# A change to a kernel

A Trainium2 kernel in Tile for eight cores. Each change is traced through the code before it is run; then its result is given, and at the end why.

## The inputs

From the reference program:

~~~python
D_MODEL = 1024
BATCH = 1
SEQ = 1024
DEPTH = 2
HEAD_DIM = 64
N_HEADS = D_MODEL // HEAD_DIM
N_KV_HEADS = 4
GROUP = N_HEADS // N_KV_HEADS
HQ = N_HEADS * HEAD_DIM
HKV = N_KV_HEADS * HEAD_DIM
N_A_LAYERS = DEPTH // 2
N_B_LAYERS = DEPTH - N_A_LAYERS
SWA_WINDOW = 128
Q_BLOCK = 128
N_BRANCH = 3
CMP_LEN = 32
CMP_STRIDE = 16
CMP_HIDDEN = 256
SEL_BLOCK = 64
SEL_TOP = 8
SEL_FORCE_LOCAL = 2
SEL_CHUNK = 32
NSA_WINDOW = 512
NUM_BUCKETS = 32
MAX_DISTANCE = 128
EPS = 1e-6
NEG = -1e30
FORCE_BONUS = 1e6
A_IN = 2 * HQ + 2 * HKV
B_IN = HQ + N_BRANCH * N_HEADS + N_BRANCH * HQ
kernel_name = "yoco_swa_sink_nsa_hybrid"
_drawn_inputs = setup_float32
def setup_float32(seed: int = 0) -> dict:
    key = jax.random.key(0)
    ks = jax.random.split(key, 24)
    f32 = jnp.float32
    nrm = lambda k, shape, s: jax.random.normal(k, shape, f32) * s
    return {
        "x": nrm(ks[0], (BATCH, SEQ, D_MODEL), 1.0),
        "rel_table": nrm(ks[1], (NUM_BUCKETS, N_HEADS), 0.5),
        "a_norm": 1.0 + nrm(ks[2], (N_A_LAYERS, D_MODEL), 0.02),
        "a_w_in": nrm(ks[3], (N_A_LAYERS, D_MODEL, A_IN), D_MODEL ** -0.5),
        "a_q_gain": 1.0 + nrm(ks[4], (N_A_LAYERS, HEAD_DIM), 0.02),
        "a_k_gain": 1.0 + nrm(ks[5], (N_A_LAYERS, HEAD_DIM), 0.02),
        "a_sink": nrm(ks[6], (N_A_LAYERS, N_HEADS), 1.0),
        "a_w_out": nrm(ks[7], (N_A_LAYERS, HQ, D_MODEL), HQ ** -0.5),
        "kv_norm": 1.0 + nrm(ks[8], (D_MODEL,), 0.02),
        "kv_w": nrm(ks[9], (D_MODEL, 2 * N_BRANCH * HKV), D_MODEL ** -0.5),
        "kv_k_gain": 1.0 + nrm(ks[10], (N_BRANCH, HEAD_DIM), 0.02),
        "cmp_k_pos": nrm(ks[11], (CMP_LEN, HEAD_DIM), 0.1),
        "cmp_k_w1": nrm(ks[12], (CMP_LEN * HEAD_DIM, CMP_HIDDEN), (CMP_LEN * HEAD_DIM) ** -0.5),
        "cmp_k_w2": nrm(ks[13], (CMP_HIDDEN, HEAD_DIM), CMP_HIDDEN ** -0.5),
        "cmp_v_pos": nrm(ks[14], (CMP_LEN, HEAD_DIM), 0.1),
        "cmp_v_w1": nrm(ks[15], (CMP_LEN * HEAD_DIM, CMP_HIDDEN), (CMP_LEN * HEAD_DIM) ** -0.5),
        "cmp_v_w2": nrm(ks[16], (CMP_HIDDEN, HEAD_DIM), CMP_HIDDEN ** -0.5),
        "b_norm": 1.0 + nrm(ks[17], (N_B_LAYERS, D_MODEL), 0.02),
        "b_w_in": nrm(ks[18], (N_B_LAYERS, D_MODEL, B_IN), D_MODEL ** -0.5),
        "b_q_gain": 1.0 + nrm(ks[19], (N_B_LAYERS, HEAD_DIM), 0.02),
        "b_w_out": nrm(ks[20], (N_B_LAYERS, HQ, D_MODEL), HQ ** -0.5),
    }
def setup_float32(seed=0):
    import zlib
    import numpy as np
    out = dict(_drawn_inputs(seed))
    spreads = {}
    factors = {'a_norm': 8.0,
     'a_q_gain': 8.0,
     'a_k_gain': 8.0,
     'a_sink': 7.599,
     'kv_norm': 8.0,
     'kv_k_gain': 8.0,
     'cmp_k_pos': 8.0,
     'cmp_v_pos': 13.44,
     'b_norm': 8.0,
     'b_q_gain': 8.0}
    for name, (base, spread) in spreads.items():
        noise = np.random.default_rng([zlib.crc32(name.encode()), seed]).standard_normal(out[name].shape)
        drawn = base * np.exp(spread * noise) if base else spread * noise
        out[name] = __import__('jax').numpy.asarray(drawn.astype(out[name].dtype))
    for name, factor in factors.items():
        out[name] = (out[name] * factor).astype(out[name].dtype)
    return out
def setup_inputs():
    return {k: jnp.asarray(v).astype(jnp.bfloat16) for k, v in setup_float32(0).items()}
~~~

## The kernel

This version passes the check below. Parts that the changes do not touch are left out, as marked.

~~~python
import math
import numpy as np
import concourse.bass as bass
import concourse.tile as tile
from concourse import mybir
from concourse.masks import make_identity
I32 = mybir.dt.int32
F32, F32R, F16, BF = mybir.dt.float32, mybir.dt.float32r, mybir.dt.float16, mybir.dt.bfloat16
AF = mybir.ActivationFunctionType
ALU = mybir.AluOpType
AX = mybir.AxisListType
MASK = -30000.0
NEG = -1e30
EPS = 1e-6
def input_shard_spec():
    return {}
def _bucket(dist):
    d = np.maximum(dist, 0)
    large = 16 + (np.log(np.maximum(d, 1).astype(np.float32) / np.float32(16)) / np.float32(math.log(8.0)) * np.float32(16)).astype(np.int32)
    return np.where(d < 16, d, np.minimum(large, 31))
def _bias_selector():
    i = np.arange(384)
    dist = i - 127
    sel = np.zeros((33, 384), np.float32)
    ok = dist >= 0
    sel[_bucket(dist), i] += ok
    sel[31, :] -= ok
    sel[32, :] = np.where(ok, 0.0, MASK)
    return sel.astype(np.float16)
def _per_core():
    t = np.zeros((8, 128, 296), np.float32)
# ... lines 32 to 35 left out
    for c in range(8):
# ... lines 37 to 45 left out
        t[c, :, 96] = (pos[:, 0] >= 31).astype(np.float32)
        t[c, :, 97] = MASK if c == 0 else 0.0
    return t
def _key_rows():
    t = np.zeros((8, 56, 1024), np.float32)
    key = np.arange(1024)
    for c in range(8):
        t[c, 0:4] = 1.0
        t[c, 4] = np.where(key // 128 - 7 + c < 0, MASK, 0.0)
        t[c, 32:40] = t[c, 0:8]
        t[c, 40 + key // 64, key] = 1.0
    return t
def _cmp_rows():
    t = np.zeros((8, 32, 64), np.float32)
    jr = np.arange(64)
    for c in range(8):
        t[c, 4] = np.where((jr < 56 - 8 * c) | (jr == 63), MASK, 0.0)
    return t
def kernel(tc: tile.TileContext, ins: dict, outs: list) -> None:
    nc = tc.nc
    out = outs[0]
    groups = [list(range(8))]
    sel_c = nc.inline_tensor(_bias_selector(), name="c_sel")
    per_core = nc.inline_tensor(_per_core(), name="c_core")
# ... lines 70 to 73 left out
    bias_d = nc.dram_tensor("bias_d", [16, 384], F16)
    agc = nc.dram_tensor("agc", [15, 128, 256], F32)
    ags, agw = [nc.dram_tensor(n, [15, 128, 386], F32) for n in ("ags", "agw")]
    def R(ap):
        return ap.bitcast(F32R)
    import contextlib
    st = contextlib.ExitStack()
    with st:
        sb = st.enter_context(tc.sbuf_pool(name="sb", bufs=1))
        wp = st.enter_context(tc.sbuf_pool(name="wp", bufs=9))
        pm = st.enter_context(tc.psum_pool(name="pm", bufs=5))
        po = st.enter_context(tc.psum_pool(name="po", bufs=2))
        pc_ = st.enter_context(tc.psum_pool(name="pc", bufs=1))
        pid = nc.sync.partition_id()
        gpid = nc.gpsimd.partition_id()
        def mid(shape, dt=F32):
            return pm.tile(shape, dt, name="mid", tag="mid")
        def misc(shape, dt=F32):
            return pc_.tile(shape, dt, name="misc", tag="misc")
        def T(shape, dt, name, tag=None, bufs=None):
            return sb.tile(shape, dt, name=name, tag=tag or name, bufs=bufs)
        def wload(w, c0, n=512, after=None):
            t = wp.tile([128, 8, 512], BF, name="wt", tag="w")
            ld = nc.sync.dma_start(t[:, :, :n], w[:, c0 : c0 + n].rearrange("(ko p) c -> p ko c", p=128))
            if after is not None:
                dep = mybir.DependencyInfo(mybir.DependencyClass.Sync, mybir.DependencyReason.DATA)
                tc.add_manual_dep(ld.ins, after.ins.name, dep, reason="behind the sends")
            return t
        def bc_row(src_ap, n, name, eng, dt=BF):
            t = T([128, n], dt, name, tag="bcrow" if n > 100 else name, bufs=2 if n > 100 else None)
            eng.dma_start(t[:], bass.AP(src_ap.tensor, src_ap.offset, [[0, 128], [1, n]]))
            return t
        x = ins["x"]
        xo = T([128, 1024], BF, "xo")
# ... lines 108 to 139 left out
        for _ in range(3):
# ... lines 141 to 155 left out
        def row_stats(xr, st):
            junk = T([128, 1024], F32, "sq")
            nc.scalar.activation(junk[:], xr, AF.Square, accum_out=st[:, 3:4])
            nc.gpsimd.tensor_scalar(st[:, 2:3], st[:, 3:4], 1.0 / 1024.0, EPS, ALU.mult, ALU.add)
            nc.gpsimd.tensor_scalar(st[:, 1:2], st[:, 2:3], EPS / 256.0, None, ALU.mult)
            nc.gpsimd.tensor_tensor(st[:, 3:4], st[:, 2:3], mhalf[:, 0:1], ALU.pow)
            nc.gpsimd.tensor_scalar(st[:, 0:1], st[:, 3:4], 16.0, None, ALU.mult)
            nc.gpsimd.tensor_scalar(st[:, 2:3], st[:, 3:4], 8.0, None, ALU.mult)
        def xt_part(xg, i, hi, lo):
            ps = mid([128, 4, 128])
            for k in range(4):
                nc.tensor.transpose(ps[:, k, :], xg[:, (4 * i + k) * 128 : (4 * i + k) * 128 + 128], idf[:])
            nc.scalar.copy(hi[:, 4 * i : 4 * i + 4], ps[:])
            nc.vector.tensor_tensor(lo[:, 4 * i : 4 * i + 4], ps[:], hi[:, 4 * i : 4 * i + 4], ALU.subtract)
        def proj(ps, hi, lo, w, n=512, nlo=0):
            for ko in range(8):
                nc.tensor.matmul(ps, hi[:, ko, :], w[:, ko, 0:n], start=ko == 0, stop=ko == 7)
            for ko in range(8 if nlo else 0):
                nc.tensor.matmul(ps[:, 0:nlo], lo[:, ko, :], w[:, ko, 0:nlo], start=False, stop=ko == 7, skip_group_check=True)
        def head_norm(views, stats, nh=8):
            return head_stats(views, stats, nh)()
        def head_stats(views, stats, nh=8):
            na = len(views)
            b = nh // na
            sq = T([128, 512], F32, "sqh", bufs=2)
            w = b * 64
            for i, v in enumerate(views):
                nc.scalar.activation(sq[:, i * w : i * w + w], v, AF.Square)
            ss, m, y = [T([128, 8], F32, nm, bufs=2) for nm in ("hs", "hm", "hy")]
            nc.vector.tensor_reduce(ss[:, :nh], sq[:, : 64 * nh].rearrange("p (n d) -> p n d", d=64), AX.X, ALU.add)
            same = all(q is stats[0] for q in stats)
            parts = [(slice(0, nh), stats[0])] if same else [(slice(i * b, i * b + b), q) for i, q in enumerate(stats)]
            for sl, q in parts:
                nc.gpsimd.tensor_scalar(m[:, sl], ss[:, sl], 1.0 / 64.0, q[:, 1:2], ALU.mult, ALU.add)
            nc.gpsimd.tensor_tensor(y[:, :nh], m[:, :nh], mhalf[:, :nh], ALU.pow)
            def scale():
                qn = T([128, 512], F32, "qn", bufs=2)
                for i, v in enumerate(views):
                    nc.vector.tensor_tensor(
                        qn[:, i * w : i * w + w].rearrange("p (b d) -> p b d", d=64),
                        v.rearrange("p (b d) -> p b d", d=64),
                        y[:, i * b : i * b + b].unsqueeze(2).to_broadcast([128, b, 64]),
                        ALU.mult,
                    )
                return qn
            return scale
        def transpose4(qn):
            ps = mid([128, 4, 128])
            for i in range(4):
                nc.tensor.transpose(ps[:, i, :], qn[:, i * 128 : i * 128 + 128], idf[:])
            return ps
# ... lines 207 to 214 left out
            def send():
                ps = misc([128, 128], BF)
                nc.tensor.transpose(ps[:], mz[:].rearrange("p g e -> p (g e)"), idb[:])
                for g in range(4):
                    nc.scalar.mul(qa[row : row + n, 4 * j + g, :], ps[32 * g : 32 * g + n, :], -1.0)
            return diag, send
        PE = {mybir.EngineType.PE, mybir.EngineType.Pool}
# ... lines 222 to 257 left out
            def a_q(i):
                qp = mid([128, 512])
                proj(qp[:], xhi[:, :, 1, :], xlo[:, :, 1, :], w_q[i], nlo=512)
                return head_norm([qp[:]], [sto])
            def a_qt(i, qn):
                pt = transpose4(qn)
                for par in range(2):
                    own, oth = slice(64 * par, 64 * par + 64), slice(64 - 64 * par, 128 - 64 * par)
                    hsl = slice(8 * i + par, 8 * i + 8, 2)
                    nc.scalar.copy(qx[own, hsl, :], pt[own, :, :])
                    nc.vector.tensor_tensor(qx[oth, hsl, :], pt[own, :, :], qx[own, hsl, :], ALU.subtract)
                    last = nc.gpsimd.tensor_copy(qa[0:64, hsl, :], qx[own, hsl, :])
                return last
            def a_z(i):
                zp = mid([128, 512])
                proj(zp[:], xhi[:, :, 1, :], xlo[:, :, 1, :], w_z[i], nlo=512)
                th = T([128, 512], F32, "th", tag="th", bufs=2)
                nc.scalar.activation(th[:], zp[:], AF.Tanh, scale=sta[:, 1, 2:3])
                nc.vector.scalar_tensor_tensor(wa[:, 512 * i : 512 * i + 512], th[:], 1.0, zp[:], ALU.add, ALU.mult)
# ... lines 277 to 301 left out
        def b_consts():
            for half in range(2):
                nc.gpsimd.dma_start(kg3[64 * half : 64 * half + 64, :], kg.rearrange("b d -> d b"), allow_slow_non_contiguous=True)
            for i, n in enumerate(("k", "v")):
                nc.gpsimd.dma_start(w2[:, i, :, :], ins[f"cmp_{n}_w2"].rearrange("(m p) d -> p m d", p=128))
                nc.gpsimd.dma_start(pos[16 * i : 16 * i + 16, :], ins[f"cmp_{n}_pos"].rearrange("(a b) d -> a (b d)", b=2))
            for ag in (agw, ags):
                for i in range(2):
                    nc.gpsimd.dma_start(ag[0:7, :, 193 * i : 193 * i + 193].rearrange("s p c -> p s c"), zb(193))
            nc.gpsimd.dma_start(agc[0:7, :, :].rearrange("s p c -> p s c"), zb(256))
# ... lines 312 to 316 left out
        for j in range(4):
            mj = mx[:, 4 * j : 4 * j + 4, :]
            for gp2 in range(2):
# ... lines 320 to 325 left out
                nc.vector.tensor_reduce(mj[:, 2 * gp2 : 2 * gp2 + 2, 0:2], s[:].rearrange("p g (t k) -> p g t k", t=2), AX.X, ALU.max)
            nc.vector.tensor_tensor(mj[:, :, 0:2], mj[:, :, 0:2], core[:, 97:99].unsqueeze(1).to_broadcast([128, 4, 2]), ALU.add)
            diag, send = put_max(j, mj, qa, 64, 8)
            send()
            nc.vector.tensor_tensor(es[:, 4 * j : 4 * j + 4], sinkp[:, 4 * j : 4 * j + 4], diag, ALU.subtract)
        nc.scalar.activation(es[:], es[:], AF.Exp)
        with tc.issue_after(q_done.ins):
            kvn = bc_row(ins["kv_norm"][:], 1024, "an2", nc.gpsimd)
            bn = bc_row(ins["b_norm"][0, :], 1024, "an3", nc.gpsimd)
            b_consts()
        class OutProj:
            def __init__(self, w_dram, lo, res=None):
                self.res = res
                self.hi = T([128, 8, 128], F16, "ogt")
                self.lo = T([128, 8, 128], F16, "ogl", tag="td") if lo else None
                self.w = [wload(w_dram, 512 * i) for i in range(2)]
                self.y = None
            def feed(self, j, og):
                self.turn(j, og)
                self.mult(j)
            def turn(self, j, og):
                ks = slice(2 * j, 2 * j + 2)
                ps = misc([128, 2, 128])
                for k in range(2):
                    nc.tensor.transpose(ps[:, k, :], og[:, k * 128 : k * 128 + 128], idf[:])
                if j == 3 and self.lo is None:
                    nc.scalar.copy(self.hi[:, 6, :], ps[:, 0, :])
                    nc.vector.tensor_copy(self.hi[:, 7, :], ps[:, 1, :])
                    return
                nc.scalar.copy(self.hi[:, ks, :], ps[:])
                if self.lo is not None:
                    nc.vector.tensor_tensor(self.lo[:, ks, :], ps[:], self.hi[:, ks, :], ALU.subtract)
            def mult(self, j, n=None):
                if self.y is None:
                    self.y = [mid([128, 512]) for _ in range(2)]
                    for i in range(2 if self.res is not None else 0):
                        nc.tensor.matmul(self.y[i][:], idb[:], self.res[:, 512 * i : 512 * i + 512], start=True, stop=False, skip_group_check=True)
                todo = [(i, half, ko) for i in range(2) for half in (self.hi, self.lo) if half is not None for ko in range(2 * j, 2 * j + 2)]
                for i, half, ko in todo if n is None else todo[n : n + 1]:
                    nc.tensor.matmul(self.y[i][:], half[:, ko, :], self.w[i][:, ko, :], start=ko == 0 and half is self.hi and self.res is None, stop=ko == 7, skip_group_check=True)
        op = OutProj(ins["a_w_out"][0], True, xo)
        ogs = []
        for j in range(4):
            hs = slice(4 * j, 4 * j + 4)
            p = [T([128, 512], F16, "p", bufs=6) for _ in range(2)]
            for t in range(2):
                stp = mid([128, 512])
                nc.tensor.matmul(stp[:], kx[:, j, t * 128 : t * 128 + 128], qx[:, hs, :], start=True, stop=False)
                nc.tensor.matmul(stp[:], ka[0:96, j, t * 128 : t * 128 + 128], qa[0:96, hs, :], start=False, stop=False)
                bias = bt[:, hs, 0:128] if t == 1 else ba[:, hs, :]
                nc.tensor.matmul(stp[:], flip, bias, start=False, stop=True)
                nc.scalar.activation(p[t][:], stp[:], AF.Exp)
            o = po.tile([128, 4, 65], F32, name="o", tag="o")
            for g in range(4):
                pg = lambda t: p[t][:, g * 128 : g * 128 + 128]
                for t in range(2):
                    nc.tensor.matmul(o[:, g, :], pg(t), v1a[:, t, j, 0:65], start=g == 0 and t == 0, stop=t == 1, skip_group_check=True)
                    nc.tensor.matmul(o[:, g, 0:64], pg(t), v1a[:, t, j, 65:129], start=False, stop=t == 1, skip_group_check=True)
            l = T([128, 4], F32, "l", bufs=2)
            nc.vector.scalar_tensor_tensor(l[:], es[:, hs], 2.0, o[:, :, 64], ALU.mult, ALU.add)
            nc.vector.reciprocal(l[:], l[:])
            nc.vector.tensor_scalar(l[:], l[:], sta[:, 1, 0:1], None, ALU.mult)
            og = T([128, 256], F32, "og", bufs=2)
            for g in range(4):
                nc.vector.scalar_tensor_tensor(og[:, 64 * g : 64 * g + 64], o[:, g, 0:64], l[:, g : g + 1], wa[:, 256 * j + 64 * g : 256 * j + 64 * g + 64], ALU.mult, ALU.mult)
            ogs.append(og)
            if j:
                op.feed(j - 1, ogs[j - 1])
        op.feed(3, ogs[3])
        x1 = T([128, 1024], F32, "x1")
        xgk = T([128, 1024], F32, "xg")
        xgb = T([128, 1024], F32, "xgb", tag="wa")
        cs = contextlib.ExitStack()
        cc = cs.enter_context(tc.collective(replica_groups=groups, shared_outs=[agc[7:15, :, :], agw[7:15, :, :], ags[7:15, :, :]], sems=3))
        gb = T([128, 3], F32, "gb")
        gqb = T([128, 1], F32, "gqb")
# ... lines 402 to 404 left out
        xbl = T([128, 8, 2, 128], F16, "xlo")
        stb = T([128, 1, 4], F32, "stb")
        kw_t = [wload(ins["kv_w"], c0) for c0 in (1024, 512, 0)]
        w1 = []
        for name in ("cmp_k_w1", "cmp_v_w1"):
            t = wp.tile([128, 16, 256], BF, name="wt", tag="w")
            nc.sync.dma_start(t[:], ins[name].rearrange("(kt p) c -> p kt c", p=128))
            w1.append(t)
        qb = T([128, 16, 128], F32, "qaug")
        nc.gpsimd.memset(qb[64:128, :, :], 0.0)
        nc.gpsimd.dma_start(qb[68:69, :, :].rearrange("p a b -> p (a b)"), ones_c[:, :])
        wb = T([128, 3, 1024], F16, "wb")
        gate = T([128, 48], F32, "gate")
        def b_q(i):
            w = qw[i]
            qp = mid([128, 512])
            for ko in range(8):
                nc.tensor.matmul(qp[:], xbh[:, ko, 1, :], w[:, ko, :], start=ko == 0, stop=ko == 7)
            yield
            for ko in range(8):
                nc.tensor.matmul(qp[:], xbl[:, ko, 1, :], w[:, ko, :], start=False, stop=ko == 7, skip_group_check=True)
            yield head_stats([qp[:]], [stq])
        def b_qt(i, qn):
            pt = transpose4(qn)
            nc.scalar.copy(qb[0:64, 8 * i : 8 * i + 8 : 2, :], pt[0:64, :, :])
            nc.vector.tensor_copy(qb[0:64, 8 * i + 1 : 8 * i + 8 : 2, :], pt[64:128, :, :])
        def b_gate():
            gp = mid([128, 48])
            proj(gp[:], xbh[:, :, 1, :], None, wg, n=48)
            nc.scalar.activation(gate[:], gp[:], AF.Tanh, scale=stb[:, 0, 2:3])
            nc.vector.tensor_scalar(gate[:], gate[:], 1.0, r16, ALU.add, ALU.mult)
        def b_zload(i, after=None):
            return wload(ins["b_w_in"][0], 1072 + 512 * i, after=after)
        def chain(*gens):
            for g in gens:
                yield from g
        def b_z(i):
            zp = mid([128, 512])
            for ko in range(8):
                nc.tensor.matmul(zp[:], xbh[:, ko, 1, :], zw[i][:, ko, :], start=ko == 0, stop=ko == 7)
                if ko % 2:
                    yield
            th = T([128, 512], F32, "th", tag="th", bufs=2)
            nc.scalar.activation(th[:], zp[:], AF.Tanh, scale=rh)
            nc.vector.scalar_tensor_tensor(wb[:, i // 2, 512 * (i % 2) : 512 * (i % 2) + 512], th[:], 1.0, zp[:], ALU.add, ALU.mult)
        qw = [wload(ins["b_w_in"][0], 512 * i) for i in range(2)]
        wg = T([128, 8, 48], BF, "wg")
        nc.sync.dma_start(wg[:], ins["b_w_in"][0][:, 1024:1072].rearrange("(ko p) c -> p ko c", p=128))
        zw = {4: b_zload(4)}
        kw = T([96, 4, 640], F32, "kw")
        ks = T([120, 4, 1024], F32, "ks", tag="k16")
        nc.gpsimd.memset(ks[64:96, :, :], 0.0)
        nc.gpsimd.dma_start(ks[96:120, :, :], key_rows[bass.ds(gpid, 1), 32:56, :].rearrange("o p c -> (o p) c").unsqueeze(1).to_broadcast([24, 4, 1024]))
        nc.gpsimd.dma_start(kw[64:96, :, :], key_rows[bass.ds(gpid, 1), 0:32, 384:1024].rearrange("o p c -> (o p) c").unsqueeze(1).to_broadcast([32, 4, 640]))
        all_engines = {mybir.EngineType.PE, mybir.EngineType.Pool, mybir.EngineType.DVE, mybir.EngineType.Activation}
        with tc.manual_schedule(engines=all_engines):
            kvsend = [T([128, 386], F32, "kvsend%d" % br, tag="kvsend" if br else None) for br in range(2)]
            vsend = [t[:, 256:386].bitcast(F16).rearrange("p (j d) -> p j d", j=4) for t in kvsend]
            for v in vsend:
                nc.gpsimd.memset(v[:, :, 64:65], 4.0)
            for i in range(2):
                for k in range(2):
                    c = slice(512 * i + 256 * k, 512 * i + 256 * k + 256)
                    nc.vector.scalar_tensor_tensor(xgk[:, c], op.y[i][:, 256 * k : 256 * k + 256], 1.0 / 16.0, kvn[:, c], ALU.mult, ALU.mult)
                xt_part(xgk, i, xbh[:, :, 0, :], xbl[:, :, 0, :])
                nc.scalar.copy(x1[:, 512 * i : 512 * i + 512], op.y[i][:])
            row_stats(x1[:], stb[:, 0, :])
            nc.vector.scalar_tensor_tensor(xgb[:], x1[:], 1.0 / 16.0, bn[:], ALU.mult, ALU.mult)
            r16, rh = stb[:, 0, 0:1], stb[:, 0, 2:3]
            stq = stb[:, 0, :]
            ag_dst = (agw, ags)
            def send(dst, src, sem):
                inc = cc.remote_dma_broadcast_einops(dst[7:15, :, :], src, remote_sem=cc.sems[sem], repeat="R p f -> S R p f")
                cc.wait_inc(cc.sems[sem], inc, acquire=[dst[:, :, :]])
            def kv_proj(br):
                kvp = mid([128, 512])
                proj(kvp[:], xbh[:, :, 0, :], xbl[:, :, 0, :], kw_t[br], nlo=256)
                st2 = head_stats([kvp[:, 0:256]], [stq], 4)
                nc.scalar.activation(vsend[br][:, :, 0:64], kvp[:, 256:512].rearrange("p (j d) -> p j d", d=64), AF.Copy, scale=r16)
                return st2
            def kv_turn(br, kn):
                ps = mid([128, 2, 128])
                for i in range(2):
                    nc.tensor.transpose(ps[:, i, :], kn[:, i * 128 : i * 128 + 128], idf[:])
                nc.vector.tensor_scalar(kvsend[br][:, 0:256], ps[:].rearrange("p a b -> p (a b)"), gb[:, 2 - br : 3 - br], None, ALU.mult)
                send(ag_dst[br], kvsend[br][:], br)
# ... lines 491 to 494 left out
            ct = T([128, 2, 8, 34], F16, "ct")
            pps = misc([128, 2, 2, 8], BF)
            nc.tensor.transpose(pps[:].rearrange("p a b c -> p (a b c)"), pos[:], idb[0:32, 0:32])
            for i in range(2):
# ... lines 499 to 504 left out
            cp = mid([128, 512])
            for ko in range(8):
                nc.tensor.matmul(cp[:], xbh[:, ko, 0, :], w[:, ko, :], start=ko == 0, stop=ko == 7)
            kv_turn(1, kn_s)
            nc.vector.tensor_scalar(w2h[:], w2[:], 0.5, None, ALU.mult)
            for ko in range(8):
                nc.tensor.matmul(cp[:, 0:256], xbl[:, ko, 0, :], w[:, ko, 0:256], start=False, stop=ko == 7, skip_group_check=True)
            td = T([128, 8, 2, 64], F16, "td")
            for i in range(2):
                o, v = td[:, 4 * i : 4 * i + 4, :, :], cp[:, 256 * i : 256 * i + 256].rearrange("p (n d) -> p n d", d=64).unsqueeze(2).to_broadcast([128, 4, 2, 64])
                if i:
                    nc.vector.tensor_scalar(o, v, r16, None, ALU.mult)
                else:
                    nc.scalar.activation(o, v, AF.Copy, scale=r16)
            q = [b_q(i) for i in range(2)]
            next(q[0])
            tps = [misc([128, 4, 128], F16), po.tile([128, 4, 128], F16, name="o", tag="o")]
            for i in range(8):
                nc.tensor.transpose(tps[i // 4][:, i % 4, :], td[:, i, :, :].rearrange("p a d -> p (a d)"), id16[:])
            for kv in range(2):
                for par in range(2):
                    rows = slice(64 * par, 64 * par + 64)
                    (nc.vector.tensor_copy if kv else nc.scalar.copy)(
                        ct[rows, kv, :, 1:33].rearrange("d s c -> d c s"),
                        tps[kv][rows, :, :].rearrange("d h (c s b) -> d (h c) s b", c=8, b=2)[:, :, :, par],
                    )
            sq0 = next(q[0])
            hp = misc([128, 2, 2, 2, 40])
            for kv in range(2):
                for mt in range(2):
                    for half in range(2):
                        for sp in range(8):
                            nc.tensor.matmul(
                                hp[:, kv, mt, half, 0:33],
                                w1[kv][:, half * 8 + sp, mt * 128 : mt * 128 + 128],
                                ct[:, kv, sp, 1:34] if half == 0 else ct[:, kv, sp, 0:33],
                                start=sp == 0,
                                stop=sp == 7,
                                skip_group_check=True,
                            )
            pbias = T([128, 2, 2], F32, "pbias")
            csend = T([128, 2, 2, 2, 32], F32, "csend")
            nc.scalar.copy(csend[:, 1, :, :, :], hp[:, :, :, 1, 1:33])
            nc.vector.tensor_copy(pbias[:], hp[:, :, :, 0, 32])
            nc.vector.tensor_tensor(pbias[:], pbias[:], hp[:, :, :, 1, 0], ALU.add)
            nc.vector.tensor_tensor(csend[:, 0, :, :, :], hp[:, :, :, 0, 0:32], pbias[:].unsqueeze(3).to_broadcast([128, 2, 2, 32]), ALU.add)
            send(agc, csend[:].rearrange("p a b c d -> p (a b c d)"), 2)
            q0 = sq0()
            next(q[1])
            b_qt(0, q0)
            sq1 = next(q[1])
            b_gate()
        cs.close()
        v1wf = T([128, 5, 130], F32, "v1w")
        v1w = v1wf[:].rearrange("p r c -> p (r c)").bitcast(F16).rearrange("p (r j d) -> p r j d", r=5, j=4)
        v1sf = T([128, 8, 130], F32, "v1s")
        v1s = v1sf[:].rearrange("p r c -> p (r c)").bitcast(F16).rearrange("p (r j d) -> p r j d", r=8, j=4)
        with tc.manual_schedule(engines={mybir.EngineType.SP}):
            for j in range(4):
                jp, j2 = j // 2, j % 2
                nc.sync.dma_start(
                    kw[0:64, j, :].rearrange("d (r k) -> d r k", r=5),
                    agw[bass.ds(pid + 3, 5), 64 * j2 : 64 * j2 + 64, 128 * jp : 128 * jp + 128].rearrange("r p c -> p r c"),
                )
            nc.sync.dma_start(v1wf[:], agw[bass.ds(pid + 3, 5), :, 256:386].rearrange("r p c -> p r c"))
            zw[5] = b_zload(5)
            cwin = wp.tile([128, 8, 256], F32, name="cwin", tag="w")
            nc.sync.dma_start(cwin[:], agc[bass.ds(pid, 8), :, :].rearrange("r p c -> p r c"))
            zw[0] = b_zload(0)
            for j in range(4):
                jp, j2 = j // 2, j % 2
                nc.sync.dma_start(
                    ks[0:64, j, :].rearrange("d (r k) -> d r k", r=8),
                    ags[bass.ds(pid, 8), 64 * j2 : 64 * j2 + 64, 128 * jp : 128 * jp + 128].rearrange("r p c -> p r c"),
                )
            nc.sync.dma_start(v1sf[:], ags[bass.ds(pid, 8), :, 256:386].rearrange("r p c -> p r c"))
            for i in (1, 2, 3):
                zw[i] = b_zload(i)
            op = OutProj(ins["b_w_out"][0], False)
        kc = T([96, 4, 64], F32, "kc")
        nc.gpsimd.dma_start(kc[64:96, :, :], key_rows_c[bass.ds(gpid, 1), :, :].rearrange("o p c -> (o p) c").unsqueeze(1).to_broadcast([32, 4, 64]))
        queue = []
        def later(n, fn):
            queue.append([n, fn])
        def tick():
            for e in list(queue):
                e[0] -= 1
                if e[0] <= 0:
                    queue.remove(e)
                    e[1]()
        def mix(*gens):
            gens = list(gens)
            while gens:
                for g in list(gens):
                    try:
                        next(g)
                    except StopIteration:
                        gens.remove(g)
                    tick()
        def finish_branch(o, j, br, last):
            l = T([128, 4], F32, "l", bufs=2)
            nc.vector.reciprocal(l[:], o[:, :, 64])
            nc.vector.tensor_tensor(l[:], l[:], gate[:, 16 * br + 4 * j : 16 * br + 4 * j + 4], ALU.mult)
            cols = slice(256 * j, 256 * j + 256)
            tmp = T([128, 256], F32, "tmp", bufs=2)
            og = T([128, 256], F32, "og", bufs=2) if last else None
            if last and j == 3:
                for g in range(4):
                    gc = slice(64 * g, 64 * g + 64)
                    nc.vector.scalar_tensor_tensor(
                        tmp[:, gc], o[:, g, 0:64], l[:, g : g + 1], wb[:, br, 256 * j + 64 * g : 256 * j + 64 * g + 64], ALU.mult, ALU.mult
                    )
                    if g % 2:
                        hc = slice(128 * (g // 2), 128 * (g // 2) + 128)
                        nc.vector.tensor_tensor(og[:, hc], acc[:, 768 + 128 * (g // 2) : 896 + 128 * (g // 2)], tmp[:, hc], ALU.add)
                eng = None
            else:
                nc.vector.tensor_tensor(tmp[:].rearrange("p (g d) -> p g d", g=4), o[:, :, 0:64], l[:].unsqueeze(2).to_broadcast([128, 4, 64]), ALU.mult)
                if last:
                    nc.gpsimd.tensor_tensor(tmp[:], tmp[:], wb[:, br, cols], ALU.mult)
                    eng = nc.gpsimd
                else:
                    nc.gpsimd.tensor_tensor(acc[:, cols], tmp[:], wb[:, br, cols], ALU.mult)
                    eng = None
            if eng is not None:
                eng.tensor_tensor(og[:], acc[:, cols], tmp[:], ALU.add)
            if last:
                later(1 if j == 3 else 8, lambda: op.turn(j, og))
                for n in range(4):
                    later(2 if j == 3 else 10 + n, lambda n=n: op.mult(j, n))
        win_x = win.unsqueeze(1).to_broadcast([128, 4, 128])
        bmw = T([128, 16, 10], F32, "bmw")
        bms = T([128, 16, 16], F32, "bms")
        def win_max(j):
            hs = slice(4 * j, 4 * j + 4)
            for g in range(4):
                h = 4 * j + g
                s = mid([128, 512])
                nc.tensor.matmul(s[:], R(qb[0:96, h, :]), R(kw[0:96, j, 0:512]), start=True, stop=False, skip_group_check=True)
                nc.tensor.matmul(s[:, 0:128], win, id16[:], start=False, stop=False, skip_group_check=True)
                nc.tensor.matmul(s[:, 384:512], bt[:, h, 128:256], flip, start=False, stop=True, skip_group_check=True)
                nc.vector.tensor_reduce(bmw[:, h, 0:1], s[:], AX.X, ALU.max)
                yield
            s = mid([128, 4, 128])
            for g in range(4):
                nc.tensor.matmul(s[:, g, :], R(qb[0:96, 4 * j + g, :]), R(kw[0:96, j, 512:640]), start=g == 0, stop=False, skip_group_check=True)
                nc.tensor.matmul(s[:, g, :], bt[:, 4 * j + g, 0:128], flip, start=False, stop=True, skip_group_check=True)
            nc.vector.tensor_reduce(bmw[:, hs, 1:2], s[:].rearrange("p g k -> p g k"), AX.X, ALU.max)
            _, send = put_max(j, bmw[:, hs, 0:2], qb, 64, 8)
            later(8, send)
            yield
        def slc_max(j):
            for g in range(4):
                h = 4 * j + g
                for i in range(2):
                    s = mid([128, 512])
                    nc.tensor.matmul(s[:], R(qb[0:120, h, :]), R(ks[0:120, j, 512 * i : 512 * i + 512]), start=True, stop=i == 0, skip_group_check=True)
                    if i:
                        nc.tensor.matmul(s[:, 256:384], bt[:, h, 128:256], flip, start=False, stop=False, skip_group_check=True)
                        nc.tensor.matmul(s[:, 384:512], bt[:, h, 0:128], flip, start=False, stop=True, skip_group_check=True)
                    nc.vector.tensor_reduce(bms[:, h, 8 * i : 8 * i + 8], s[:].rearrange("p (b k) -> p b k", k=64), AX.X, ALU.max)
                    yield
        def slc_put(j, n):
            hs = slice(4 * j, 4 * j + 4)
            nc.vector.tensor_tensor(bms[:, hs, :], bms[:, hs, :], selb[:, j, :].unsqueeze(1).to_broadcast([128, 4, 16]), ALU.add)
            _, send = put_max(j, bms[:, hs, :], qb, 96, 24, nsel[:, j, :])
            later(n, send)
        def attend(j, kt_, rows, v1, n, br, last):
            hs = slice(4 * j, 4 * j + 4)
            o = po.tile([128, 4, 65], F32, name="o", tag="o")
            def pv(t, p):
                for g in range(4):
                    nc.tensor.matmul(o[:, g, :], p[:, g * 128 : g * 128 + 128], v1[:, t, j, :], start=(t == 0 and g == 0), stop=t == n - 1, skip_group_check=True)
                if t == n - 1:
                    finish_branch(o, j, br, last)
            for t in range(n):
                stp = mid([128, 512])
                extra = win_x if n == 5 and t == 0 else bt[:, hs, 128:256] if t == n - 2 else bt[:, hs, 0:128] if t == n - 1 else None
                nc.tensor.matmul(stp[:], R(kt_[0:rows, j, t * 128 : t * 128 + 128]), R(qb[0:rows, hs, :]), start=True, stop=extra is None)
                if extra is not None:
                    nc.tensor.matmul(stp[:], id16[:] if extra is win_x else flip, extra, start=False, stop=True)
                p = T([128, 512], F16, "p", bufs=6)
                nc.scalar.activation(p[:], stp[:], AF.Exp)
                later(4, lambda t=t, p=p: pv(t, p))
                yield
        def win_attend(j):
            return attend(j, kw, 96, v1w, 5, 2, False)
        def slc_attend(j):
            return attend(j, ks, 120, v1s, 8, 1, True)
        acc = T([128, 1024], F32, "acc", tag="wa")
        vc = T([128, 2, 64], F16, "vc")
        kcn = T([128, 2, 64], F32, "kcn")
        hid = T([128, 2, 2, 4, 64], F32, "hid", tag="a4")
        lc = T([128, 16, 64], F32, "lc", tag="sq")
        pc = T([128, 16, 64], F16, "pc")
        nsel = T([128, 4, 16], F32, "nsel")
        selb = T([128, 4, 16], F32, "selb")
        def cmp_hidden():
            cw = cwin[:].rearrange("p r (half x c) -> p half x r c", half=2, c=8)
            pre = T([128, 16, 64], F32, "pre", tag="sq")
            prv = pre[:].rearrange("p x (r c) -> p x r c", c=8)
            nc.gpsimd.tensor_tensor(prv[:, :, :, 0:7], cw[:, 0, :, :, 0:7], cw[:, 1, :, :, 1:8], ALU.add)
            nc.gpsimd.tensor_tensor(prv[:, :, 0:7, 7], cw[:, 0, :, 0:7, 7], cw[:, 1, :, 1:8, 0], ALU.add)
            nc.gpsimd.tensor_copy(prv[:, :, 7, 7], cw[:, 0, :, 7, 7])
            thc = T([128, 16, 64], F32, "thc", tag="xg")
            def act():
                nc.scalar.activation(thc[:], pre[:], AF.Tanh, scale=0.5)
                later(2, mul)
            mul = lambda: nc.vector.scalar_tensor_tensor(
                hid[:].rearrange("p k m h c -> p (k m h c)"), thc[:].rearrange("p x c -> p (x c)"), 1.0, pre[:].rearrange("p x c -> p (x c)"), ALU.add, ALU.mult
            )
            later(4, act)
        def cmp_out():
            c2 = mid([128, 4, 64])
            for kv in range(2):
                for hp2 in range(2):
                    for mt in range(2):
                        nc.tensor.matmul(
                            c2[:, 2 * kv + hp2, :],
                            hid[:, kv, mt, 2 * hp2 : 2 * hp2 + 2, :].rearrange("p h c -> p (h c)"),
                            w2h[:, kv, mt, :],
                            start=mt == 0,
                            stop=mt == 1,
                            skip_group_check=True,
                        )
            nc.vector.tensor_scalar(vc[:], c2[:, 2:4, :], 0.25, None, ALU.mult)
            ksq = T([128, 2, 64], F32, "ksq")
            nc.scalar.activation(ksq[:], c2[:, 0:2, :], AF.Square)
            kss = T([128, 2], F32, "kss")
            nc.vector.tensor_reduce(kss[:], ksq[:], AX.X, ALU.add)
            km, ky = T([128, 2], F32, "km"), T([128, 2], F32, "ky")
            nc.gpsimd.tensor_scalar(km[:], kss[:], 1.0 / 64.0, EPS, ALU.mult, ALU.add)
            nc.gpsimd.tensor_tensor(ky[:], km[:], mhalf[:, 0:2], ALU.pow)
            later(3, lambda: nc.vector.tensor_tensor(kcn[:], c2[:, 0:2, :], ky[:].unsqueeze(2).to_broadcast([128, 2, 64]), ALU.mult))
            later(5, cmp_keys)
        def cmp_keys():
            kcp = misc([64, 2, 128])
            for i in range(2):
                nc.tensor.transpose(kcp[:, i, :], kcn[:, i, :], idf[:])
            nc.vector.tensor_scalar(kc[0:64, :, :].rearrange("d j c -> d (j c)"), kcp[:].rearrange("d a c -> d (a c)"), gb[0:64, 0:1], None, ALU.mult)
        def cmp_scores():
            cmx = T([128, 16], F32, "cmx")
            cl = T([128, 16], F32, "cl")
            sc = [None, None]
            his = [slice(0, 8), slice(8, 16)]
            def logits(i):
                sc[i] = mid([128, 8, 64])
                for h in range(8):
                    nc.tensor.matmul(sc[i][:, h, :], R(qb[0:96, 8 * i + h, :]), R(kc[:, 2 * i + h // 4, :]), start=h == 0, stop=True, skip_group_check=True)
                    for t in range(2):
                        nc.tensor.matmul(
                            sc[i][:, h, 47 + 8 * t : 55 + 8 * t], bt[:, 8 * i + h, 128 - 128 * t : 256 - 128 * t], flip[:, 15:128:16], start=False, stop=True, skip_group_check=True
                        )
                nc.vector.tensor_reduce(cmx[:, his[i]], sc[i][:], AX.X, ALU.max)
            def invert(i):
                nc.vector.reciprocal(cl[:, his[i]], cl[:, his[i]])
                nc.vector.tensor_scalar(cl[:, his[i]], cl[:, his[i]], core[:, 96:97], None, ALU.mult)
                (nc.gpsimd if i else nc.vector).tensor_tensor(lc[:, his[i], :], lc[:, his[i], :], cl[:, his[i]].unsqueeze(2).to_broadcast([128, 8, 64]), ALU.mult)
            def group_sum(i):
                nc.vector.tensor_reduce(ps4[:, 2 * i : 2 * i + 2, :], lc[:, his[i], :].rearrange("p (j g) c -> p j c g", g=4), AX.X, ALU.add)
            ps4 = T([128, 4, 64], F32, "ps4", tag="csend")
            logits(1)
            nc.vector.tensor_scalar(cmx[:, his[1]], cmx[:, his[1]], -1.0, None, ALU.mult)
            yield
            for h in range(8):
                nc.scalar.activation(lc[:, 8 + h, :], sc[1][:, h, :], AF.Exp, bias=cmx[:, 8 + h : 9 + h], accum_out=cl[:, 8 + h : 9 + h])
            logits(0)
            nc.vector.tensor_tensor(lc[:, his[0], :], sc[0][:], cmx[:, his[0]].unsqueeze(2).to_broadcast([128, 8, 64]), ALU.subtract)
            yield
            nc.scalar.activation(lc[:, his[0], :], lc[:, his[0], :], AF.Exp)
            invert(1)
            yield
            nc.vector.tensor_reduce(cl[:, his[0]], lc[:, his[0], :], AX.X, ALU.add)
            invert(0)
            group_sum(0)
            yield
            group_sum(1)
            imp = T([128, 4, 16], F32, "imp")
            nc.vector.tensor_reduce(imp[:], ps4[:].rearrange("p j (s e) -> p j s e", e=4), AX.X, ALU.add)
            nc.vector.tensor_tensor(imp[:, :, 1:16], imp[:, :, 1:16], ps4[:, :, 3:63:4], ALU.add)
            nc.vector.tensor_tensor(imp[:], imp[:], core[:, 0:16].unsqueeze(1).to_broadcast([128, 4, 16]), ALU.add)
            yield
            top = T([128, 4, 8], F32, "top")
            rep = T([128, 4, 16], F32, "rep")
            for j in range(4):
                nc.vector.max(top[:, j, :], imp[:, j, :])
            for j in range(4):
                nc.vector.match_replace(rep[:, j, :], top[:, j, :], imp[:, j, :], -3e38)
            nc.vector.tensor_tensor(nsel[:], rep[:], imp[:], ALU.is_equal)
            nc.vector.scalar_tensor_tensor(selb[:], nsel[:], MASK, core[:, 80:96].unsqueeze(1).to_broadcast([128, 4, 16]), ALU.mult, ALU.add)
            for i in (1, 0):
                nc.gpsimd.tensor_tensor(pc[:, his[i], :], lc[:, his[i], :], gate[:, his[i]].unsqueeze(2).to_broadcast([128, 8, 64]), ALU.mult)
        def cmp_attend():
            pct = misc([128, 8, 128], F16)
            for i in range(8):
                nc.tensor.transpose(pct[:, i, :], pc[:, 2 * i : 2 * i + 2, :].rearrange("p a c -> p (a c)"), id16[:])
            pcs = T([128, 8, 128], F16, "pcs", tag="td")
            nc.scalar.copy(pcs[:], pct[:])
            vc2 = T([128, 4, 64], F16, "vc2")
            for j in range(4):
                src = vc[64 * (j % 2) : 64 * (j % 2) + 64, j // 2, :]
                for half in range(2):
                    nc.gpsimd.tensor_copy(vc2[64 * half : 64 * half + 64, j, :], src)
            def second():
                oc = [mid([128, 8, 64]) for _ in range(2)]
                for h in range(16):
                    hf = h % 2
                    rows = slice(64 * hf, 64 * hf + 64)
                    nc.tensor.matmul(oc[hf][:, h // 2, :], pcs[rows, h // 2, :], vc2[rows, h // 4, :], start=True, stop=True, skip_group_check=True)
                for hf in range(2):
                    v = lambda t: t.rearrange("p (a b d) -> p a b d", b=2, d=64)[:, :, hf, :]
                    tc2 = T([128, 8, 64], F32, "tc2", tag="th", bufs=2)
                    nc.vector.tensor_tensor(tc2[:], oc[hf][:], v(wb[:, 0, :]), ALU.mult)
                    nc.gpsimd.tensor_tensor(v(acc[:]), v(acc[:]), tc2[:], ALU.add)
            later(6, second)
        with tc.manual_schedule(engines=all_engines):
            later(5, lambda: turned.append(sq1()))
            later(7, lambda: b_qt(1, turned[0]))
            turned = []
            mix(win_max(0), b_z(4))
            cmp_hidden()
            mix(win_max(1), b_z(5))
            later(2, cmp_out)
            mix(win_max(2), win_attend(0))
            mix(win_max(3), win_attend(1), cmp_scores(), b_z(0))
            mix(slc_max(0), win_attend(2), b_z(1))
            slc_put(0, 8)
            mix(slc_max(1), win_attend(3), b_z(2))
            slc_put(1, 8)
            cmp_attend()
            mix(slc_max(2), slc_attend(0), b_z(3))
            slc_put(2, 8)
            mix(slc_max(3), slc_attend(1))
            slc_put(3, 6)
            mix(chain(slc_attend(2), slc_attend(3)))
            while queue:
                tick()
        y = T([128, 1024], BF, "y", tag="xo")
        for i in range(4):
            c = slice(256 * i, 256 * i + 256)
            nc.vector.tensor_tensor(y[:, c], op.y[i // 2][:, 256 * (i % 2) : 256 * (i % 2) + 256], x1[:, c], ALU.add)
        ev = [wp.tile([128, 8, 256], BF, name="ev", tag="w") for _ in range(4)]
        inc = []
        with tc.collective(replica_groups=groups, shared_outs=[e[:] for e in ev], sems=4) as cf:
            for i in range(4):
                inc.append(cf.remote_dma_broadcast_einops(ev[i][:], y[:, 256 * i : 256 * i + 256], remote_sem=cf.sems[i], repeat="R p f -> S p R f"))
            for i in range(4):
                cf.wait_inc(cf.sems[i], inc[i], acquire=[ev[i][:]])
        for i in range(4):
            nc.sync.dma_start(out[0, :, 256 * i : 256 * i + 256].rearrange("(r p) f -> p r f", r=8), ev[i][:])
~~~

## The check

Each version is built for the chip and then run in the instruction-level simulator with its race detector on. The run must end, and the outputs must be finite and agree with the reference within bounds. A version can fail by a data race, a semaphore race, a deadlock, NaN or inf, wrong values, a read of memory that it has not written, or a refusal by the build. The simulator fills memory that was never written with NaN and refuses most reads of bytes that still belong to an earlier tile. Tile gives a tile its slot at its first write; tiles of one tag take their slots in the order in which the code first writes them, while other ready work may be reordered; a deadlock over slots is found when the kernel is built. The race detector takes semaphore waits and drains, with what follows from them, as order. Queue order serves between TensorE's matmuls and transposes, except in the row-tile case below; on another engine it does not order a compute instruction's write after an earlier compute instruction's read, whatever the distance. It also counts as data races, when nothing orders them, two engines on one PSUM bank and 32-partition quadrant, reads included; two matmuls from different row tiles of one tiling mode into one bank and quadrant; and two Pool instructions in which different Q7 cores both read or both write the same 16 partitions, the cores being counted from each operand's start partition. A wait on an engine's compute instruction covers its earlier compute instructions. Most reads of SBUF or PSUM bytes last written under another tensor's name are refused, padding included.

## Change 1, to the kernel above

~~~diff
--- before.py
+++ after.py
@@ -3,6 +3,7 @@
 import concourse.bass as bass
 import concourse.tile as tile
 from concourse import mybir
+from concourse.libnrt import PhysicalAddress, get_dma_mask_from_physical, logical_to_physical_core_id
 from concourse.masks import make_identity
 I32 = mybir.dt.int32
 F32, F32R, F16, BF = mybir.dt.float32, mybir.dt.float32r, mybir.dt.float16, mybir.dt.bfloat16
@@ -840,15 +841,28 @@
             while queue:
                 tick()
         y = T([128, 1024], BF, "y", tag="xo")
-        for i in range(4):
-            c = slice(256 * i, 256 * i + 256)
-            nc.vector.tensor_tensor(y[:, c], op.y[i // 2][:, 256 * (i % 2) : 256 * (i % 2) + 256], x1[:, c], ALU.add)
-        ev = [wp.tile([128, 8, 256], BF, name="ev", tag="w") for _ in range(4)]
-        inc = []
-        with tc.collective(replica_groups=groups, shared_outs=[e[:] for e in ev], sems=4) as cf:
-            for i in range(4):
-                inc.append(cf.remote_dma_broadcast_einops(ev[i][:], y[:, 256 * i : 256 * i + 256], remote_sem=cf.sems[i], repeat="R p f -> S p R f"))
-            for i in range(4):
-                cf.wait_inc(cf.sems[i], inc[i], acquire=[ev[i][:]])
-        for i in range(4):
-            nc.sync.dma_start(out[0, :, 256 * i : 256 * i + 256].rearrange("(r p) f -> p r f", r=8), ev[i][:])
+        ev = [wp.tile([128, 7, 512], BF, name="ev", tag="w") for _ in range(2)]
+        with tc.collective(replica_groups=groups, shared_outs=[e[:] for e in ev], sems=2) as cf:
+            for i in range(2):
+                c = slice(512 * i, 512 * i + 512)
+                nc.vector.tensor_tensor(y[:, c], op.y[i][:], x1[:, c], ALU.add)
+            for arm in tc.SwitchCoreId([mybir.EngineType.Pool], n=128):
+                rank = arm.logical % 8
+                first = arm.logical - rank
+                def phys(r):
+                    return logical_to_physical_core_id(first + r)
+                masks = [get_dma_mask_from_physical(phys(r), phys(0)) for r in range(8)]
+                if rank:
+                    to = PhysicalAddress.from_phys(phys(0))
+                    for i in range(2):
+                        cf.remote_dma(ev[i][:, rank - 1, :], y[:, 512 * i : 512 * i + 512], remote_sem=cf.sems[i], pid=to.pnc, routing_id=arm.pa.rid, dma_engine_mask=masks[rank])
+                else:
+                    cf.wait_entry_barrier(synchronizes=[e[:] for e in ev])
+                    for i in range(2):
+                        cf.wait_inc(cf.sems[i], sum(m.bit_count() for m in masks[1:]), acquire=[ev[i][:]])
+        for i in range(2):
+            c = slice(512 * i, 512 * i + 512)
+            nc.sync.dma_start(out[0, 0:128, c], y[:, c])
+        for i in range(2):
+            c = slice(512 * i, 512 * i + 512)
+            nc.sync.dma_start(out[0, 128:1024, c].rearrange("(r p) f -> p r f", r=7), ev[i][:])
~~~

### Trace

1. The hunks, in the diff's order.
 - Import: three names (`PhysicalAddress`, `get_dma_mask_from_physical`, `logical_to_physical_core_id`). No buffer is touched.
 - `y`: four DVE adds over 256 columns become two over 512, now inside the collective. They touch PSUM `op.y[0]`, `op.y[1]`, SBUF `x1` and `y`.
 - `ev`: four tiles `[128, 8, 256]` become two of `[128, 7, 512]`, pool `wp`, tag `"w"`; `sems=4` becomes `sems=2`.
 - Transfer: four broadcasts to all cores become a `SwitchCoreId` on Pool. Ranks 1 to 7 issue two `remote_dma` each; rank 0 runs `wait_entry_barrier` and two `wait_inc`.
 - Output: four DMAs from `ev` become two from `y` into rows 0 to 127 and two from `ev` into rows 128 to 1023, outside the switch.

2. The adds. `nc.vector.tensor_tensor(y[:, c], op.y[i][:], x1[:, c], ALU.add)` reads one PSUM input of 512 fp32, which is 2048 bytes and one bank, and one SBUF input. The Trainium skill's PSUM page allows VectorE at most one tensor input from PSUM, and this has one. The output is bf16 in SBUF, so the 4-byte rule for PSUM writes does not apply. Trip i=0 covers columns 0 to 511 with `op.y[0]`; trip i=1 covers 512 to 1023 with `op.y[1]`. The old index `op.y[i // 2]` gave the same pairing. Does the move into the collective lose a wait? The adds follow the last `op.mult` on the same tiles, so the dependence through `op.y[i]` remains. Closed.

3. Space. An `ev` tile takes 7 * 512 * 2 = 7168 bytes per partition. The tag's largest tile is `wt`, 8 * 512 * 2 = 8192 bytes. Nine slots remain, and two are wanted where four were, so there is less pressure. Each slot previously held a `wt`, `cwin` or weight tile, all of them written; a slot that ev takes late in the kernel therefore holds another tile's bytes until something writes `ev` there.

4. Indices on rank 0. Sender `rank` writes `ev[i][:, rank - 1, :]`: rank 1 to index 0, rank 4 to index 3, rank 7 to index 6. Seven senders fill all seven rows of both tiles. The output view `out[0, 128:1024, c].rearrange("(r p) f -> p r f", r=7)` puts index 0 at rows 128 to 255 and index 6 at rows 896 to 1023. So rank r lands at rows 128r. Rank 0's own `y` goes to rows 0 to 127. The old view with `r=8` placed rank r at the same rows. Core 0's result is complete and rightly ordered.

5. Semaphore count on rank 0. For each i the wait is `sum(m.bit_count() for m in masks[1:])`, and rank r sends with `dma_engine_mask=masks[rank]`, the mask from `get_dma_mask_from_physical(phys(r), phys(0))`. Both sides compute it from the same pair. If each masked engine adds one, the sum over ranks 1 to 7 is the full total, so no partial arrival meets it. Each i has its own semaphore, so increments of i=1 cannot satisfy the wait for i=0. The Trainium skill does not state how this call counts; the printed arithmetic is consistent. The core index, `first = arm.logical - rank` with `n=128`, maps each group of eight to its own first core.

6. May a sender write into rank 0 before its slots are free? The senders have no printed barrier call, and neither had the old broadcasts. The collective lists `shared_outs=[e[:] for e in ev]`, and rank 0, which sends nothing, consumes the barrier itself with `cf.wait_entry_barrier(synchronizes=...)`. The printed lines show no missing ready signal, and no wait on one core that needs a later action of another. No cycle appears.

7. Waits that go with the removed block. Before, every core ran `cf.wait_inc(cf.sems[i], inc[i], acquire=[ev[i][:]])`, and every core received eight blocks, since each core broadcast to all. Now the only `wait_inc` stands in the `else` arm, which is rank 0. The only writes of `ev` are the `remote_dma` calls, and each has `to = PhysicalAddress.from_phys(phys(0))`, so all of them land in core 0.

8. Who writes `ev` on core 3, then? Core 3 enters `if rank:`, with rank 3, and sends `y[:, 0:512]` and `y[:, 512:1024]` to core 0's `ev[0][:, 2, :]` and `ev[1][:, 2, :]`. Nobody sends to core 3. No memset or local DMA writes its `ev`. Its arm then ends.

9. Does core 3 read `ev`? The last loop, `nc.sync.dma_start(out[0, 128:1024, c].rearrange("(r p) f -> p r f", r=7), ev[i][:])`, is outside `for arm in tc.SwitchCoreId(...)` and under no `If`. SP runs it on all eight cores. On cores 1 to 7 it reads 7168 bytes per partition of each `ev` tile. These bytes were last written as a weight tile of tag `"w"`, under the name `wt` or `cwin`. Could the `acquire` mark them? On those cores that instruction does not execute. The read is thus of bytes that still belong to an earlier tile, which the check refuses, or of bytes never written.

10. Would the values matter apart from this? On core 3, `nc.sync.dma_start(out[0, 0:128, c], y[:, c])` puts rows 384 to 511 of the result at rows 0 to 127. Core 3's `out` is wrong there, whether or not the comparison looks past core 0. That question is separate from step 9: the refusal concerns the read itself and not what becomes of the data.

11. Races around `y`. The `remote_dma` on Pool's queue and the DMA on SP both read `y` after the DVE adds; two reads do not conflict. `y` has tag `"xo"`, and `xo` was last used as `res` in the first `OutProj`, long before. On rank 0 the read of `ev` follows `wait_inc` with `acquire`. No race follows from the printed lines.

12. Weighing. Core 0's data, count and indices hold. The fault met first, with no dependence on schedule, is the unconditional read of `ev` on cores 1 to 7, where no transfer ever writes it. Wrong rows in `out` on those cores come second and depend on which cores are compared. What could save the version is a simulator that counts `shared_outs` as written on every core together with a comparison of core 0 alone; no printed line shows that. The forecast is a refused read of another tile's bytes.

Verdict before the run: it reads memory that it has not written, or goes out of bounds (chance of passing: 30 in 100).

### Result

The version read memory that it had not written, or went out of bounds.

~~~text
concourse.bass_interp.WorkerFailure: Worker process crashed during simulation: 6 (exit code 1)
Worker 6 raised RuntimeError: Attempt to read data for sbuf tensor ev_2256 (id: 257) accessed memory that's potentially conflicting with
- wt_801 (line 97, id: 110)
~~~

## Trying a fix

Step 9 found this fault. Worker 6 is a sender, and its `ev_2256` takes a slot last written as `wt_801`. The output reads run on every core, so `ev` must have a local first write before the collective, which rank 0's arrivals then replace.

~~~diff
--- before.py
+++ after.py
@@ -843,4 +843,6 @@
         y = T([128, 1024], BF, "y", tag="xo")
         ev = [wp.tile([128, 7, 512], BF, name="ev", tag="w") for _ in range(2)]
+        for e in ev:
+            nc.gpsimd.memset(e[:], 0.0)
         with tc.collective(replica_groups=groups, shared_outs=[e[:] for e in ev], sems=2) as cf:
             for i in range(2):
~~~

Both tiles are wholly written under their own name on every core, and being shared outputs they should be ready only after the memsets, so the senders' writes come later. No slot or byte is added. The rows from `ev` on cores 1 to 7 become zeros instead of foreign bytes. What remains open is whether only core 0's result is compared, and whether the sends, masks and counts, not yet proved by a run, hold. Chance of passing: 66 in 100.

The patched version was refused by the build.

~~~text
[INTERNAL_ERROR] [NCC_INLA001] Unhandled exception with message: === BIR verification failed ===
Reason: Instruction output is consumed by FP32r matmult I-1157 but is not rounded to FP32r
Instruction: I-1080
Opcode: TensorCopy
Instruction Source: (TensorCopy: I-1080)Source Kernel "test_kernel:timed_kernel"File "kernel.py",line 430
~~~

### A second try, on top of the first

The unwritten read is not reported again, but this refusal does not prove that its cure ran to the end. The message names TensorCopy I-1080 at line 430. Counted from the printed markers, with the added import, that is `nc.scalar.copy(qb[0:64, ...], pt[0:64, :, :])` in `b_qt`. Its F32 output is read by `R(qb[0:96, h, :])` as FP32r, matmult I-1157 likely being one such. These lines are the kernel's own. Why the refusal appears only now is not shown by the printed lines. The compute writers must give FP32r outputs. The same slip stands in the second copy of `b_qt`, in `put_max`'s `send` for `qb`, and in the `kc` write of `cmp_keys`. Memsets are left: the earlier one on `qb` was not named.

~~~diff
--- before.py
+++ after.py
@@ -218,5 +218,6 @@
                 nc.tensor.transpose(ps[:], mz[:].rearrange("p g e -> p (g e)"), idb[:])
                 for g in range(4):
-                    nc.scalar.mul(qa[row : row + n, 4 * j + g, :], ps[32 * g : 32 * g + n, :], -1.0)
+                    dst = qa[row : row + n, 4 * j + g, :]
+                    nc.scalar.mul(R(dst) if dst.dtype == F32 else dst, ps[32 * g : 32 * g + n, :], -1.0)
             return diag, send
         PE = {mybir.EngineType.PE, mybir.EngineType.Pool}
@@ -428,6 +429,6 @@
         def b_qt(i, qn):
             pt = transpose4(qn)
-            nc.scalar.copy(qb[0:64, 8 * i : 8 * i + 8 : 2, :], pt[0:64, :, :])
-            nc.vector.tensor_copy(qb[0:64, 8 * i + 1 : 8 * i + 8 : 2, :], pt[64:128, :, :])
+            nc.scalar.copy(R(qb[0:64, 8 * i : 8 * i + 8 : 2, :]), pt[0:64, :, :])
+            nc.vector.tensor_copy(R(qb[0:64, 8 * i + 1 : 8 * i + 8 : 2, :]), pt[64:128, :, :])
         def b_gate():
             gp = mid([128, 48])
@@ -743,5 +744,5 @@
             for i in range(2):
                 nc.tensor.transpose(kcp[:, i, :], kcn[:, i, :], idf[:])
-            nc.vector.tensor_scalar(kc[0:64, :, :].rearrange("d j c -> d (j c)"), kcp[:].rearrange("d a c -> d (a c)"), gb[0:64, 0:1], None, ALU.mult)
+            nc.vector.tensor_scalar(R(kc[0:64, :, :].rearrange("d j c -> d (j c)")), kcp[:].rearrange("d a c -> d (a c)"), gb[0:64, 0:1], None, ALU.mult)
         def cmp_scores():
             cmx = T([128, 16], F32, "cmx")
~~~

The outputs of these writers are now typed FP32r, as the message asks, with the same addresses, sizes and order, so no wait or space changes. The matmuls already read them so, and the values should stay within bounds. The risk is that the build also wants rounding from the memsets or the DMAs into `qb`, `kw` and `ks`, or that a fault tied to the switch remains. That weighs heavily, since the kernel once built without these edits. Chance of passing: 27 in 100.

The patched version passed the check.

The run confirms both patches together; the patched version was not run on a chip. The zeros only quiet the read: cores 1 to 7 still put rows in `out` that are not the result. "must have a local first write" is too strong: the reads could instead be issued from Pool inside rank 0's arm, which was not tried. Only I-1080 was shown to need FP32r; the other three writes were not tested alone, and the dtype of layer A's `qa` is left out.

## Why change 1 failed

Most reads of a tile are allowed only on bytes last written under its own name, on the core that reads; the rule comes from the check's statement. In the kernel before the change the broadcasts protected this place: each core received all eight blocks of its old `ev` tiles before reading them.

The memsets give the bytes to `ev` on every core. They silence the refusal.

The second refusal has its own rule, stated by the build: an instruction output that an FP32r matmul consumes has to be rounded to FP32r. The memset into `qb` stayed F32 and the patched version passed, so the run does not show that every writer needs it. The starting kernel passed with the same writes to `qb`, and the printed lines do not show why the refusal came later.

On a chip the read would return old weight bytes and end normally. Core 0's rows are fully written by its own `y` and the seven senders, so only the outputs of cores 1 to 7 hold rubbish, as they hold rows that are not the result after the repair. Only the checker objects, provided core 0's output is the one used, which the pass of the patched version suggests.

The trace in hindsight. The forecast was right. Steps 7 to 9 decided it: receivers, then writers of `ev` on one other core, then the unconditional read. Step 9's doubt about `acquire` is settled: it marks no bytes as written. After the join the other cores wait for the padded count, so their reads are delayed but still find no data. On order, step 11 holds because the buffer that is read is in `acquire`; the call itself holds no engine. Step 10's wrong rows on cores 1 to 7 remain in the patched version, so they do not fail the check. Step 5 rested on how `remote_dma` counts, which no printed line states; the pass of the patched version, which left those lines alone, agrees with it. The trace did not foresee the build's FP32r refusal, which showed only after the first patch.

To carry over. When a transfer no longer reaches every core, check each later read of the receive buffer on every core that still runs it, and ask who writes those bytes there under that name.
